# A change to a kernel

A Trainium2 kernel in raw Bass for eight cores. Each change is traced through the code before it is run; then its result is given, and at the end why.

## The reference

~~~python
import jax, jax.numpy as jnp
from jax import lax
import numpy as np
D_MODEL = 2048
BATCH = 8
SEQ = 2048
DEPTH = 4
CHUNK = 64
QBLK = 128
EPS = 1e-6
A_HEADS = 8
A_NOPE = 128
A_ROPE = 64
A_VDIM = 128
A_QLORA = 512
A_KVLORA = 256
ROPE_THETA = 10000.0
B_HEADS = 8
B_HDIM = 128
B_PREV = 8
B_BAND = (B_PREV + 1) * CHUNK
REL_CLIP = 128
SG_WIDTH = D_MODEL
SG_GROUPS = 8
SG_LEN = 128
A_WIDTH = A_HEADS * A_VDIM
B_WIDTH = B_HEADS * B_HDIM
AB_WIDTH = A_WIDTH + B_WIDTH
AB_IN = A_QLORA + A_KVLORA + A_ROPE + 3 * B_WIDTH + AB_WIDTH
N_EVEN = (DEPTH + 1) // 2
N_ODD = DEPTH // 2
kernel_name = "hybrid_mla_bandattn_gmlp_sandwich_adaln"
def rmsnorm(x, g):
    xf = x.astype(jnp.float32)
    y = xf * lax.rsqrt(jnp.mean(xf * xf, axis=-1, keepdims=True) + EPS)
    return y.astype(x.dtype) * g
def layernorm(x, g, b):
    xf = x.astype(jnp.float32)
    mu = jnp.mean(xf, axis=-1, keepdims=True)
    var = jnp.mean(jnp.square(xf - mu), axis=-1, keepdims=True)
    return ((xf - mu) * lax.rsqrt(var + EPS)).astype(x.dtype) * g + b
def rope(x, pos):
    half = x.shape[-1] // 2
    freqs = ROPE_THETA ** (-jnp.arange(half, dtype=jnp.float32) / half)
    ang = pos[:, None] * freqs[None, :]
    cos = jnp.cos(ang)[:, None, :].astype(x.dtype)
    sin = jnp.sin(ang)[:, None, :].astype(x.dtype)
    x1, x2 = x[..., :half], x[..., half:]
    return jnp.concatenate([x1 * cos - x2 * sin, x1 * sin + x2 * cos], axis=-1)
def chunk_causal_attention(q, k, v):
    bsz, s_len, h, dk = q.shape
    nb = s_len // QBLK
    scale = dk ** -0.5
    qb = q.reshape(bsz, nb, QBLK, h, dk).swapaxes(0, 1)
    kchunk = jnp.arange(s_len) // CHUNK
    def one(args):
        qi, i = args
        s = jnp.einsum('bqhd,bkhd->bhqk', qi, k, preferred_element_type=jnp.float32) * scale
        qchunk = (i * QBLK + jnp.arange(QBLK)) // CHUNK
        mask = kchunk[None, :] <= qchunk[:, None]
        p = jax.nn.softmax(jnp.where(mask, s, -jnp.inf), axis=-1)
        return jnp.einsum('bhqk,bkhd->bqhd', p.astype(v.dtype), v)
    o = lax.map(one, (qb, jnp.arange(nb)))
    return o.swapaxes(0, 1).reshape(bsz, s_len, h, v.shape[-1])
def chunk_band_attention(q, k, v, rel_table):
    bsz, s_len, h, d = q.shape
    nc = s_len // CHUNK
    scale = d ** -0.5
    pad = ((0, 0), (B_PREV * CHUNK, 0), (0, 0), (0, 0))
    kp = jnp.pad(k, pad)
    vp = jnp.pad(v, pad)
    rel = (B_PREV * CHUNK + jnp.arange(CHUNK))[:, None] - jnp.arange(B_BAND)[None, :]
    bias = rel_table[:, jnp.clip(rel, -REL_CLIP, REL_CLIP) + REL_CLIP].astype(jnp.float32)
    def one(i):
        qi = lax.dynamic_slice_in_dim(q, i * CHUNK, CHUNK, axis=1)
        kb = lax.dynamic_slice_in_dim(kp, i * CHUNK, B_BAND, axis=1)
        vb = lax.dynamic_slice_in_dim(vp, i * CHUNK, B_BAND, axis=1)
        s = jnp.einsum('bqhd,bkhd->bhqk', qi, kb, preferred_element_type=jnp.float32) * scale + bias[None]
        valid = (i - B_PREV) * CHUNK + jnp.arange(B_BAND) >= 0
        p = jax.nn.softmax(jnp.where(valid[None, None, None, :], s, -jnp.inf), axis=-1)
        return jnp.einsum('bhqk,bkhd->bqhd', p.astype(vb.dtype), vb)
    o = lax.map(one, jnp.arange(nc))
    return o.swapaxes(0, 1).reshape(bsz, s_len, h, d)
def mla_band_mixer(h, w_in, g_q, w_uq, g_kv, w_ukv, rel_table, w_out, pos):
    bsz, s_len, _ = h.shape
    z = h @ w_in
    o1 = A_QLORA
    o2 = o1 + A_KVLORA
    o3 = o2 + A_ROPE
    o4 = o3 + B_WIDTH
    o5 = o4 + B_WIDTH
    o6 = o5 + B_WIDTH
    cq, ckv, kr, bq, bk, bv, gate = jnp.split(z, [o1, o2, o3, o4, o5, o6], axis=-1)
    q = (rmsnorm(cq, g_q) @ w_uq).reshape(bsz, s_len, A_HEADS, A_NOPE + A_ROPE)
    q = jnp.concatenate([q[..., :A_NOPE], rope(q[..., A_NOPE:], pos)], axis=-1)
    kv = (rmsnorm(ckv, g_kv) @ w_ukv).reshape(bsz, s_len, A_HEADS, A_NOPE + A_VDIM)
    kr = rope(kr[:, :, None, :], pos)
    k = jnp.concatenate([kv[..., :A_NOPE], jnp.broadcast_to(kr, (bsz, s_len, A_HEADS, A_ROPE))], axis=-1)
    oa = chunk_causal_attention(q, k, kv[..., A_NOPE:]).reshape(bsz, s_len, A_WIDTH)
    shp = (bsz, s_len, B_HEADS, B_HDIM)
    ob = chunk_band_attention(bq.reshape(shp), bk.reshape(shp), bv.reshape(shp), rel_table)
    ob = ob.reshape(bsz, s_len, B_WIDTH)
    y = jnp.concatenate([oa, ob], axis=-1) * jax.nn.silu(gate)
    return y @ w_out
def spatial_gating_mixer(h, w_in, ln_g, ln_b, w_s, b_s, w_out):
    bsz, s_len, _ = h.shape
    u, v, gate = jnp.split(h @ w_in, 3, axis=-1)
    v = layernorm(v, ln_g, ln_b)
    n = s_len // SG_LEN
    dg = SG_WIDTH // SG_GROUPS
    v = v.reshape(bsz, n, SG_LEN, SG_GROUPS, dg)
    cpos = jnp.arange(SG_LEN) // CHUNK
    mask = cpos[None, :] <= cpos[:, None]
    ws = jnp.where(mask[None], w_s, jnp.zeros((), w_s.dtype))
    sv = jnp.einsum('gij,bnjgd->bnigd', ws, v) + b_s.T[:, :, None]
    y = u * sv.reshape(bsz, s_len, SG_WIDTH) * jax.nn.silu(gate)
    return y @ w_out
def setup_inputs(seed: int = 0) -> dict:
    key = jax.random.key(seed)
    ks = jax.random.split(key, 20)
    f32 = jnp.float32
    nrm = lambda k, shp, s: jax.random.normal(k, shp, f32) * s
    return {
        "x": nrm(ks[0], (BATCH, SEQ, D_MODEL), 1.0),
        "c": nrm(ks[1], (BATCH, D_MODEL), 1.0),
        "w_mod": nrm(ks[2], (DEPTH, D_MODEL, 3 * D_MODEL), 0.5 * D_MODEL ** -0.5),
        "b_mod": nrm(ks[3], (DEPTH, 3 * D_MODEL), 0.01),
        "g_pre": 1.0 + nrm(ks[4], (DEPTH, D_MODEL), 0.05),
        "g_post": 1.0 + nrm(ks[5], (DEPTH, D_MODEL), 0.05),
        "ab_w_in": nrm(ks[6], (N_EVEN, D_MODEL, AB_IN), D_MODEL ** -0.5),
        "a_g_q": 1.0 + nrm(ks[7], (N_EVEN, A_QLORA), 0.05),
        "a_w_uq": nrm(ks[8], (N_EVEN, A_QLORA, A_HEADS * (A_NOPE + A_ROPE)), A_QLORA ** -0.5),
        "a_g_kv": 1.0 + nrm(ks[9], (N_EVEN, A_KVLORA), 0.05),
        "a_w_ukv": nrm(ks[10], (N_EVEN, A_KVLORA, A_HEADS * (A_NOPE + A_VDIM)), A_KVLORA ** -0.5),
        "b_rel_bias": nrm(ks[11], (N_EVEN, B_HEADS, 2 * REL_CLIP + 1), 0.5),
        "ab_w_out": nrm(ks[12], (N_EVEN, AB_WIDTH, D_MODEL), AB_WIDTH ** -0.5),
        "sg_w_in": nrm(ks[13], (N_ODD, D_MODEL, 3 * SG_WIDTH), D_MODEL ** -0.5),
        "sg_ln_g": 1.0 + nrm(ks[14], (N_ODD, SG_WIDTH), 0.05),
        "sg_ln_b": nrm(ks[15], (N_ODD, SG_WIDTH), 0.01),
        "sg_w_s": nrm(ks[16], (N_ODD, SG_GROUPS, SG_LEN, SG_LEN), 0.5 * SG_LEN ** -0.5),
        "sg_b_s": 1.0 + nrm(ks[17], (N_ODD, SG_GROUPS, SG_LEN), 0.05),
        "sg_w_out": nrm(ks[18], (N_ODD, SG_WIDTH, D_MODEL), SG_WIDTH ** -0.5),
    }
def reference(x, c, w_mod, b_mod, g_pre, g_post, ab_w_in, a_g_q, a_w_uq, a_g_kv, a_w_ukv,
              b_rel_bias, ab_w_out, sg_w_in, sg_ln_g, sg_ln_b, sg_w_s, sg_b_s, sg_w_out):
    pos = jnp.arange(x.shape[1], dtype=jnp.float32)
    cs = jax.nn.silu(c)
    for l in range(DEPTH):
        mod = cs @ w_mod[l] + b_mod[l]
        shift, scale, gate = jnp.split(mod[:, None, :], 3, axis=-1)
        h = rmsnorm(x, g_pre[l]) * (1 + scale) + shift
        i = l // 2
        if l % 2 == 0:
            y = mla_band_mixer(h, ab_w_in[i], a_g_q[i], a_w_uq[i], a_g_kv[i], a_w_ukv[i],
                               b_rel_bias[i], ab_w_out[i], pos)
        else:
            y = spatial_gating_mixer(h, sg_w_in[i], sg_ln_g[i], sg_ln_b[i], sg_w_s[i],
                                     sg_b_s[i], sg_w_out[i])
        x = x + gate * rmsnorm(y, g_post[l])
    return x
~~~

## The kernel

This version passes the check below. Parts that the changes do not touch are left out, as marked.

~~~python
import numpy as np
from contextlib import ExitStack
import concourse.bass as bass
import concourse.mybir as mybir
from concourse.bass_utils import run_bass_kernel_spmd
F32 = mybir.dt.float32
BF16 = mybir.dt.bfloat16
AF = mybir.ActivationFunctionType
ALU = mybir.AluOpType
S = 2048
D = 2048
DEPTH = 4
# ... lines 13 to 30 left out
def _merge(d, s):
    for k, v in s.items():
        if d.get(k, 0) < v:
            d[k] = v
class Prog:
# ... lines 36 to 55 left out
    def _publish(self, r, w, wp, key, val):
        for t in r:
            if t.r.get(key, 0) < val:
# ... lines 59 to 65 left out
        for t in wp:
# ... lines 67 to 71 left out
            else:
                if t.w.get(key, 0) < val:
                    t.w[key] = val
    def op(self, eng, fn, r=(), w=(), wp=(), sig=True, dma=False):
# ... lines 76 to 79 left out
        wp = [u for t in wp for u in (t, *t.al)]
        mine = ()
        if eng != "pe":
            xs = [t for t in (*r, *w, *wp) if t.psum]
            if xs:
# ... lines 85 to 88 left out
                for t in xs:
                    for d_ in (t.w, t.r, t.pr):
                        for k, v in d_.items():
                            if k != eng and waits.get(k, 0) < v:
                                waits[k] = v
                own = waits.get(eng)
# ... lines 95 to 114 left out
        elif xs:
            ownv = max([t.ow[1] for t in xs if t.ow[0] == eng], default=0)
            for t in r:
                ownv = max(ownv, t.w.get(eng, 0))
            for t in w:
                if not t.psum:
                    ownv = max(ownv, t.w.get(eng, 0), t.r.get(eng, 0))
            for t in wp:
                ownv = max(ownv, t.r.get(eng, 0))
                if not t.closed:
                    ownv = max(ownv, t.pr.get(eng, 0))
# ... lines 126 to 129 left out
        if dma:
# ... lines 131 to 134 left out
            if self.dval[q][slot] > 0:
                waits[key] = max(waits.get(key, 0), self.dval[q][slot])
# ... lines 137 to 162 left out
    def emit(self, eng, e):
        seen = {}
        for waits, fn, inc in self.stream[eng]:
            for k, v in waits.items():
                if seen.get(k, 0) >= v:
# ... lines 168 to 174 left out
def build(depth=DEPTH):
# ... lines 176 to 210 left out
    with es:
# ... lines 212 to 214 left out
        G = [RG[r][:, 0:32768].rearrange("p (k t) -> p k t", t=2048) for r in range(2)]
# ... lines 216 to 245 left out
        def gt(r, ks, ts_):
            return [GT[r][k][t] for k in ks for t in ts_]
# ... lines 248 to 299 left out
        def dma(q, o, i, r=(), w=(), wp=()):
            P.op(q, lambda e: e.dma_start(out=o, in_=i), r=r, w=w, wp=wp, dma=True)
        def dmaT(o, i, r=(), w=(), wp=()):
            P.op("sp", lambda e: e.dma_start_transpose(out=o, in_=i), r=r, w=w, wp=wp, dma=True)
# ... lines 304 to 318 left out
        def wload(view, src, toks, behind=()):
            dma("pool", view, src.rearrange("(k p) c -> p k c", p=128), r=behind, w=toks)
        def strip_rows(v):
            return v.rearrange("(j c) -> j c", c=512).unsqueeze(1).to_broadcast([4, 32, 512])
        class Mods:
# ... lines 324 to 335 left out
            def load(self):
                if self.nl < len(self.loads) and self.nl < self.nop // self.nkc + len(self.bufs):
                    (l, k), j, kc = self.loads[self.nl]
                    buf, toks = self.bufs[self.nl % len(self.bufs)]
                    c0 = k * 2048 + j * 512
                    wload(buf.rearrange("p (k c) -> p k c", c=512), w_mod[l, kc * 128:(kc + self.nkc) * 128, c0:c0 + 512], toks)
                    self.nl += 1
                    self.at.append(self.clock)
            def op(self):
# ... lines 345 to 354 left out
                buf, toks = self.bufs[n % len(self.bufs)]
                if j == 0 and kc == 8:
                    dma("sp", self.rt, strip_rows(b_mod[l, k * 2048:(k + 1) * 2048]), w=self.rtt)
                w = buf[:, q * 512:(q + 1) * 512]
                sc = ccol_t[:, kc:kc + 1]
                if kc == 0:
                    ts("dve", acc[:], w, sc, None, ALU.mult, None, r=toks + [c_t], w=[acc_t])
                else:
                    stt("dve", acc[:], w, sc, acc[:], ALU.mult, ALU.add, r=toks + [c_t, acc_t], w=[acc_t])
# ... lines 364 to 376 left out
            def fin(self, b):
# ... lines 378 to 385 left out
                if j == 3:
                    if k:
                        dma("sp", acc[:], strip_rows(g_pre[l] if k == 1 else g_post[l]), w=[acc_t])
                    self.row = (l, k, self.clock + (self.lag if k else 0))
            def finish(self):
# ... lines 391 to 399 left out
                dma("sp", MODROW[l, k].rearrange("(j c) -> j c", c=512), rt[0:128:32, :], r=rtt, w=[MR_t[l][k]])
# ... lines 401 to 403 left out
        def consts():
            dma("sp", ccol_t[:], ccol[:, :], wp=[c_t])
            dma("sp", crep_t[:], crep[:, :], wp=[c_t])
# ... lines 407 to 412 left out
        def xbuf(t, hx):
# ... lines 414 to 418 left out
            return G[hx][:, 8 * k:8 * k + 8, 1024:1536].bitcast(F32), gt(hx, range(8 * k, 8 * k + 8), range(8, 12))
# ... lines 420 to 422 left out
        def load_ab(l):
            dma("sp", Rf(A_KB, 8), rep_row(MODROW[l, 1]), r=[MR_t[l][1]], w=RT(A_KB, 8))
            dma("sp", Rf(B_KB, 8), rep_row(MODROW[l, 0]), r=[MR_t[l][0]], w=RT(B_KB, 8))
# ... lines 426 to 430 left out
        def h_shift(x, xt, ht, htt, hr, t):
            tt("dve", b3(ht), x, b3(Rf(B_KB, 8)), ALU.add, r=xt + RT(B_KB, 8), w=htt)
            dmaT(G[hr][:, :, tile(t)], ht, r=htt, w=gt(hr, T16, [t]))
        def load_tile(t, hx, Xcur):
            x, xt = xbuf(t, hx)
            dma("sp", x, b3(Xcur[tile(t), :]), r=[X_t[id(Xcur)][t]], w=xt)
        def boundary(l, yr, ym, wout, corder, Xcur, Xnext, last, begun=None, odd=False, mid=None):
# ... lines 438 to 440 left out
            def chain_a(t):
# ... lines 442 to 446 left out
                act(G[yr][:, :, tile(t)], ps.rearrange("p (k c) -> p k c", c=128), AF.Square, r=pt, w=s_ + gt(yr, T16, [t]), accum=st[:, c:c + 1])
# ... lines 448 to 450 left out
                dma("sp", b3(Xnext[tile(t), :]), x, r=xt, w=[X_t[id(Xnext)][t]])
# ... lines 452 to 456 left out
            def chain_last(t):
# ... lines 458 to 467 left out
                for cg in range(4):
# ... lines 469 to 472 left out
                    dma("sp", b3(Xnext[tile(t), cg * 512:(cg + 1) * 512]), xv, r=xt, wp=[X_t[id(Xnext)][t]])
            if odd:
                loadx(0)
            dma("sp", Rf(0, 8), rep_row(MODROW[l, 2]), r=[MR_t[l][2]], w=RT(0, 8))
            loadx(1)
            for t in range(16):
# ... lines 479 to 481 left out
                for u, cgs in (((0, (0, 1)), (1, (0, 1)), (0, (2, 3))) if t == 0 else ((1, (2, 3)),) if t == 1 else ((t, corder),)) if begun else ((t, corder),):
                    for cg in cgs:
                        for n in range(begun.get(cg, 0) if begun and u == 0 else 0, 16):
# ... lines 485 to 507 left out
        def load_lowrank_rows(i):
            dma("sp", Wf(28, 2), rep_row(a_g_q[i]), w=WT(28, 2))
            dma("sp", Wf(30, 1), rep_row(a_g_kv[i]), w=WT(30, 1))
        def load_lowrank_rest(i):
            wload(Wb(0, 10).rearrange("p (k c) -> p k c", c=320), ab_w_in[i, :, 512:832], WT(0, 10))
            for kc in range(4):
                dma("pool", Wb(12 + kc, 1).rearrange("p (h c) -> p h c", c=64),
                    a_w_uq[i, kc * 128:(kc + 1) * 128, :].rearrange("p (h c) -> p h c", c=192)[:, :, 128:192], w=WT(12 + kc, 1))
        def cq_tile(t, hr, yr, wcq, wcqt, late=None, split=None):
# ... lines 517 to 520 left out
            sgt = gt(yr, [ch], range(4 * q, 4 * q + 4))
            if split is not None:
                sg, sgt = Wb(16 + k, 1), WT(16 + k, 1)
            def one(kc):
                mm(bank(b), G[hr][:, kc, tile(t)], wcq[:, kc, :], kc == 0, kc == 15, r=[GT[hr][kc][t]] + wcqt(kc), w=[PS_t[b]], sig=(kc == 15))
            def put():
                dmaT(G[yr][:, 12:16, tile(t)], sg, r=sgt, w=gt(yr, range(12, 16), [t]))
# ... lines 528 to 542 left out
        def ckv_pass(hr, yr):
            Y = G[yr]
# ... lines 545 to 554 left out
            def ckv(t):
                b = nb()
                for kc in range(16):
                    mm(bank(b)[:, 0:320], G[hr][:, kc, tile(t)], Wb(0, 10)[:, kc * 320:(kc + 1) * 320], kc == 0, kc == 15,
                       r=[GT[hr][kc][t]] + WT(0, 10), w=[PS_t[b]], sig=(kc == 15))
# ... lines 560 to 573 left out
            def qr(t):
# ... lines 575 to 589 left out
                dmaT(Y[:, 4:12, tile(t)], sv, r=svt, w=gt(yr, range(4, 12), [t]))
# ... lines 591 to 593 left out
        def even_layer(i, l, hr, mods, lowrank, wout, first_x):
            yr = 1 - hr
            H, Y = G[hr], G[yr]
# ... lines 597 to 599 left out
            def ldg(n):
                a = 16 + 8 * (n % 2) if n < 8 else 16 + 4 * (n % 2)
                wload(Wb(a, 4).rearrange("p (k c) -> p k c", c=128), w_in[:, 3904 + n * 128:4032 + n * 128], WT(a, 4))
            def ldw(n):
                if n < 8:
                    a = 16 + 8 * (n % 2)
                    wload(Wb(a + 4, 1).rearrange("p (k c) -> p k c", c=128), a_w_uq[i, :, n * 192:n * 192 + 128], WT(a + 4, 1))
                    wload(Wb(a + 5, 1).rearrange("p (k c) -> p k c", c=256), a_w_ukv[i, :, n * 256:(n + 1) * 256], WT(a + 5, 1))
                else:
                    m, p = n - 8, n % 2
                    for a, c0 in ((4 * p, 832), (8 + 4 * p, 1856)):
                        wload(Wb(a, 4).rearrange("p (k c) -> p k c", c=128), w_in[:, c0 + m * 128:c0 + (m + 1) * 128], WT(a, 4))
            def ldv(p):
                wload(Wb(24, 8).rearrange("p (k c) -> p k c", c=256), w_in[:, 2880 + p * 256:2880 + (p + 1) * 256], WT(24, 8))
            def ldtb(m):
                a = 24 + 2 * (m % 2)
                v = Rf(a, 2)[:, 0:384]
                dma("sp", v, tb43[i, m], w=RT(a, 2))
# ... lines 618 to 669 left out
            def rhs_h(kc, tg):
                return H[:, kc, tg * 512:(tg + 1) * 512], gt(hr, [kc], range(4 * tg, 4 * tg + 4))
            def rhs_cq(kc, tg):
                return Y[:, 12 + kc, tg * 512:(tg + 1) * 512], gt(yr, [12 + kc], range(4 * tg, 4 * tg + 4))
            def rhs_ckv(kc, tg):
                return Y[:, 8 + kc, tg * 512:(tg + 1) * 512], gt(yr, [8 + kc], range(4 * tg, 4 * tg + 4))
            def tgs(tg):
                return slice(tg * 512, (tg + 1) * 512)
            def gate_fill(n, tg):
# ... lines 679 to 681 left out
                for j in range(4):
                    for kc in range(16):
                        def f(b, last, t=4 * tg + j, j=j, kc=kc):
                            mm(bank(b)[:, j * 128:(j + 1) * 128], H[:, kc, tile(t)], wv[:, kc, :], kc == 0, kc == 15,
                               r=gt(hr, [kc], [t]) + WT(a, 4), w=[PS_t[b]], sig=last)
                        items.append((f, 0.26))
                def done(b):
# ... lines 689 to 692 left out
                    later.append([3, b, lambda: stt("dve", Y[:, yc[n], tgs(tg)], th, 1.0, bank(b), ALU.add, ALU.mult, r=[PS_t[b]] + tht,
                                                    w=gt(yr, [yc[n]], range(4 * tg, 4 * tg + 4))), (n, tg)])
# ... lines 695 to 700 left out
            def vbuf(n):
                p = n % 2
                if n >= 8 and (n - 8) % 4 < 2:
                    c0 = 14 * 2048 + 2064 * p
                    lin = gt(yr, [14, 15], T16) + [GX_t[yr]]
# ... lines 706 to 728 left out
            def va_fill(n, tg, eng="dve"):
# ... lines 730 to 733 left out
                for j in range(4):
                    for kc in range(2):
                        def f(b, last, j=j, kc=kc):
                            t = 4 * tg + j
                            lv, lt = Y[:, 8 + kc, tile(t)], gt(yr, [8 + kc], [t])
# ... lines 739 to 747 left out
            def vb_fill(p, t2):
                wv = Wb(24, 8).rearrange("p (k c) -> p k c", c=256)
                items = []
                for j in range(2):
                    for kc in range(16):
                        def f(b, last, j=j, kc=kc):
                            t = 2 * t2 + j
                            mm(bank(b)[:, j * 256:(j + 1) * 256], H[:, kc, tile(t)], wv[:, kc, :], kc == 0, kc == 15,
                               r=gt(hr, [kc], [t]) + WT(24, 8), w=[PS_t[b]], sig=last)
# ... lines 757 to 812 left out
            def load_wout(cg):
                wload(H[:, :, tgs(cg)], ab_w_out[i, :, tgs(cg)], gt(hr, T16, range(4 * cg, 4 * cg + 4)))
# ... lines 815 to 817 left out
            MB = Mods(mods[1], 1, [(RG[yr][:, Yb + 512 * k:Yb + 512 * k + 512], gt(yr, [12], range(4 * k, 4 * k + 4))) for k in range(4)],
                      RG[yr][:, Yb + 2048:Yb + 3072], gt(yr, [13], range(8)), RG[yr][:, Yb + 3072:Yb + 4096].bitcast(F32), gt(yr, [13], range(8, 16)), 4)
# ... lines 820 to 844 left out
            def s_stage(x):
# ... lines 846 to 852 left out
                if n < 8:
# ... lines 854 to 856 left out
                    mm(ps, Y[:, kc, tile(kt)], Y[:, rc, qs], False, True, r=gt(yr, [kc], [kt]) + gt(yr, [rc], range(4 * g, 4 * g + 4)), w=[PS_t[b]], sig=True)
# ... lines 858 to 896 left out
            def fin(n, g, pr):
# ... lines 898 to 912 left out
                if (n, g) in half:
                    dmaT(Y[:, yc[n], tgs(g)].rearrange("p (t d) -> p t d", d=128), sv, r=svt, w=gt(yr, [yc[n]], range(4 * g, 4 * g + 4)))
# ... lines 915 to 1004 left out
        def wv_load(i, cg, behind=()):
            a = 16 * (cg % 2)
            wload(Wb(a, 16).rearrange("p (k c) -> p k c", c=512), sg_w_in[i, :, 2048 + cg * 512:2048 + (cg + 1) * 512], WT(a, 16), behind)
        def odd_layer(i, l, hr, mods, next_wcq):
            yr = 1 - hr
            H, Y = G[hr], G[yr]
# ... lines 1011 to 1031 left out
            def setup(part):
# ... lines 1033 to 1041 left out
                dma("sp", lng, lng_col[:, i * 16:(i + 1) * 16], w=lt)
                dma("sp", lnb, lnb_col[:, i * 16:(i + 1) * 16], wp=lt)
                dma("pool", raw, sg_w_s[i].rearrange("g i j -> i g j"), w=rawt)
                dma("sp", bsr, rep_row(sg_b_s[i]), w=bsrt)
# ... lines 1046 to 1055 left out
            def v_tile(cg, t):
# ... lines 1057 to 1059 left out
                for kc in range(16):
                    mm(bank(b), H[:, kc, tile(t)], wv[:, kc, :], kc == 0, kc == 15, r=gt(hr, [kc], [t]) + WT(a, 16), w=[PS_t[b]], sig=(kc == 15))
                s_, stt_ = tmpb()
                act(s_, bank(b), AF.Copy, r=[PS_t[b]], w=stt_)
                dma("sp", VR[tile(t), cg * 512:(cg + 1) * 512], s_, r=stt_, wp=[VR_t[t]])
# ... lines 1065 to 1075 left out
            def v_load(t):
                a = 8 + 8 * (t % 2)
                dma("sp", Rf(a, 8), VR[tile(t), :], r=[VR_t[t]], w=RT(a, 8))
# ... lines 1079 to 1084 left out
            def mix(t):
                va = 24 + 4 * (t % 2)
                for q in range(4):
# ... lines 1088 to 1095 left out
                    for fc in fcs:
                        j = fc - 4 * q
                        src = bank(b)[:, j * 128:(j + 1) * 128]
                        if fc in late:
                            if tmp is None:
                                tmp, tmt = tmpb()
                            stt("dve", tmp[:, j * 128:(j + 1) * 128], src, lng[:, fc:fc + 1], E[:, fc, :], ALU.mult, ALU.add,
                                r=[PS_t[b]] + lt + Et, wp=tmt)
                        else:
                            stt("dve", Y[:, fc, tile(t)], src, lng[:, fc:fc + 1], E[:, fc, :], ALU.mult, ALU.add,
                                r=[PS_t[b]] + lt + Et, w=gt(yr, [fc], [t]))
                    if late:
                        j0, j1 = late[0] - 4 * q, late[-1] - 4 * q + 1
                        yv = Y[:, 4 * q + j0:4 * q + j1, tile(t)]
                        yt = gt(yr, late, [t])
# ... lines 1111 to 1115 left out
            def pair_load(pr):
                u, ut, g, gtt = pair_views(pr)
                wload(u, w_in[:, pr * 256:(pr + 1) * 256], ut)
                wload(g, w_in[:, 4096 + pr * 256:4096 + (pr + 1) * 256], gtt)
            def unit(fc, tg):
# ... lines 1121 to 1125 left out
                for b, wv, wt in ((bg, g, gtt), (bu, u, ut)):
                    for kc in range(16):
                        mm(bank(b), wv[:, kc, cs], H[:, kc, rs], kc == 0, kc == 15, r=gt(hr, [kc], range(4 * tg, 4 * tg + 4)) + wt, w=[PS_t[b]], sig=(kc == 15))
# ... lines 1129 to 1132 left out
                if nd:
                    yv = Y[:, fc, tg * 512:tg * 512 + nd * 128]
                    yt = gt(yr, [fc], range(4 * tg, 4 * tg + nd))
                    tt("pool", sg[:, 0:nd * 128], sg[:, 0:nd * 128], yv, ALU.mult, r=sgt + yt, w=sgt)
                tt("dve", Y[:, fc, rs], bank(bu), sg, ALU.mult, r=[PS_t[bu]] + sgt, w=gt(yr, [fc], ts_))
# ... lines 1138 to 1173 left out
            for p in range(12):
                steps = 16 if p < 4 else 8
                for s in range(steps):
                    if (p, s) == (3, 8):
                        tk["v"] = False
                    if p < 11 and s == (1 if p > 3 else 5 if p == 3 else 3):
                        next_weights(p)
                    if p < 4:
                        v_tile(p, s)
                        if (p, s) in SETUP:
                            setup(SETUP.index((p, s)))
                        if p == 3:
                            if s == 2:
                                v_load(0)
                                v_load(1)
                            if s >= 9 and s % 2 == 1:
                                v_norm((s - 9) // 2)
                                v_load((s - 9) // 2 + 2)
                                if s >= 11:
                                    mix((s - 11) // 2)
                                    state["mix"] += 1
                    else:
                        pr = p - 4
                        pump(p, s, True)
                        if p == 9 and s == 7:
                            wload(Rb(24, 16).rearrange("p (k c) -> p k c", c=512), sg_w_out[i, :, 1024:1536], RT(24, 16))
                        if pr < 7:
                            unit(2 * pr + s // 4, s % 4)
                        else:
                            unit(2 * pr + s % 2, s // 2)
                            if s == 0:
                                wload(Wb(0, 16).rearrange("p (k c) -> p k c", c=512), sg_w_out[i, :, 1536:2048], WT(0, 16))
                            if s % 2 == 1:
                                tg = s // 2
                                if tg < 2:
                                    wload(H[:, :, tg * 512:(tg + 1) * 512], sg_w_out[i, :, tg * 512:(tg + 1) * 512], gt(hr, T16, range(4 * tg, 4 * tg + 4)))
                                elif tg == 3 and next_wcq is not None:
                                    next_wcq(hr)
                        if state["mix"] < 16:
                            t = state["mix"]
                            if t + 1 < 16:
                                v_norm(t + 1)
                                if t + 3 < 16:
                                    v_load(t + 3)
                            mix(t)
                            state["mix"] += 1
                    pump(p, s)
                if p == 2:
                    if M.pend is not None:
                        M.fin(nb())
                    M.clock += M.lag
                    M.finish()
                    assert M.nop == M.nkc * M.nl
            assert not M.left(), M.left()
        def startup():
            hr, yr = 0, 1
            H = G[hr]
            consts()
            ident = Rf(0, 1)[:, 0:128]
            dma("sp", ident, ident_in[:, :], w=RT(0, 1))
            mc = Rf(1, 1)[:, 0:48]
            dma("sp", mc, mcol[:, :], w=RT(1, 1))
            csc = Rb(2, 1)[:, 0:16]
            cp("dve", csc, ccol_t[:], r=[c_t], w=RT(2, 1))
            xs = {}
            for t in range(16):
                if 8 <= t < 10:
                    c = 8 * (t - 8)
                    xs[t] = (H[:, c:c + 8, 1536:2048].bitcast(F32), gt(hr, range(c, c + 8), range(12, 16)))
                elif 10 <= t < 12:
                    a = 8 * (t - 9)
                    xs[t] = (b3(Rf(a, 8)), RT(a, 8))
                else:
                    k = (6, 7)[t] if t < 2 else t - 2 if t < 8 else t - 12
                    xs[t] = (b3(RG[yr][:, k * 4096:(k + 1) * 4096].bitcast(F32)), gt(yr, [2 * k, 2 * k + 1], T16))
            NF = 6
            A, B = ab_t[:, 0:16], ab_t[:, 16:32]
            WCQ = Rb(28, 16).rearrange("p (k c) -> p k c", c=512)
            junk, jt = Rb(4, 4), RT(4, 4)
            mq = [(0, 8, third, 4 * h, 4) for third in (1, 0) for h in range(4)]
# ... lines 1254 to 1278 stand in the diff
                if r0 + nr == 16:
                    o = (A if third else B)[:, c:c + nc_]
                    tt("dve", o, bank(7)[:, c0:c0 + nc_], mc[:, c0:c0 + nc_], ALU.add, r=[PS_t[7]] + RT(1, 1), wp=[ab_tok[third]])
                    if third:
                        stt("dve", o, o, 1.0, mc[:, 32 + c:32 + c + nc_], ALU.add, ALU.mult, r=[ab_tok[1]] + RT(1, 1), w=[ab_tok[1]])
            def loadx(t, after=()):
                x, xt = xs[t]
                dma("sp", x, b3(x_in[tile(t), :]), r=[X_t[id(x_in)][t]] + list(after), w=xt)
            def scale(t):
                x, xt = xs[t]
                c, s_ = newst()
                act(b3(junk), x, AF.Square, r=xt, w=s_ + jt, accum=st[:, c:c + 1])
                rs = rstd_of(c, s_, D)
                ts("dve", x, x, rs, None, ALU.mult, None, r=xt + s_, w=xt)
            ev = {"k": 0, "banks": (6, 7)}
            def turn(p, j):
                b = ev["banks"][ev["k"] % len(ev["banks"])]
                for q in range(2):
                    kc = 2 * j + q
                    for i in range(2):
                        x, xt = xs[2 * p + i]
                        o = bank(b)[:, (2 * q + i) * 128:(2 * q + i + 1) * 128]
                        src = x[:, kc // 2, (kc % 2) * 128:(kc % 2 + 1) * 128]
                        P.op("pe", lambda e, o=o, src=src: e.transpose(o, src, ident), r=xt + RT(0, 1), w=[PS_t[b]], sig=(q == 1 and i == 1))
                for q in range(2):
                    kc = 2 * j + q
                    o = H[:, kc, p * 256:(p + 1) * 256]
                    i_ = bank(b)[:, q * 256:(q + 1) * 256]
                    w = gt(hr, [kc], [2 * p, 2 * p + 1])
                    if ev["k"] % 2:
                        act(o, i_, AF.Identity, r=[PS_t[b]] + ab_tok, w=w, bias=B[:, kc:kc + 1], scale=A[:, kc:kc + 1])
                    else:
                        ts("dve", o, i_, A[:, kc:kc + 1], B[:, kc:kc + 1], ALU.mult, ALU.add, r=[PS_t[b]] + ab_tok, w=w)
                ev["k"] += 1
            def cq(t, b):
                return cq_tile(t, hr, yr, WCQ, lambda kc: RT(28 + kc, 1), split=b)
            for k in range(8):
                mod_load(k)
                if k == 5:
                    wload(WCQ, ab_w_in[0, :, 0:512], RT(28, 16))
            for t in range(NF):
                loadx(t)
            load_lowrank_rows(0)
            for t in range(NF):
                scale(t)
            first = [cq(t, t) for t in range(NF)]
# ... lines 1325 to 1332 stand in the diff
                    for p in range(NF // 2):
                        turn(p, j)
                        if j > j0 and j1 < 8:
                            for t in (2 * p, 2 * p + 1):
                                for _ in range(2):
                                    first[t][0].pop(0)()
                if j1 == 8:
                    scale(6)
                    scale(7)
                for t in range(NF):
                    while len(first[t][0]) > 16 - 2 * j1:
                        first[t][0].pop(0)()
                    if j1 == 8:
                        first[t][1]()
                if k1 == 12:
                    loadx(6, mbuf(14)[1][:1])
                    loadx(7, mbuf(15)[1][:1])
                    loadx(8)
                    loadx(9)
            ev.update(k=0, banks=range(6))
            for p in range(3, 9):
                c0 = cq(2 * p - 2, 6) if p > 3 else None
                c1 = cq(2 * p - 1, 7) if p > 3 else None
                for j in range(8):
                    if p < 8:
                        turn(p, j)
                    k = {0: 0, 1: 1}.get(j) if p == 3 else {2: 0, 4: 1}.get(j)
                    if k is not None and 2 * p + 2 + k < 16:
                        scale(2 * p + 2 + k)
                    if p > 3:
                        c = c0 if j < 4 else c1
                        for _ in range(4):
                            c[0].pop(0)()
                        if not c[0]:
                            c[1]()
                if p < 5:
                    loadx(2 * p + 6)
                    loadx(2 * p + 7)
                if p == 5:
                    load_lowrank_rest(0)
            dma("sp", Rf(0, 4), ropec[:, :], w=RT(0, 4))
            dma("sp", Rf(4, 4), ropes[:, :], w=RT(4, 4))
        def whole():
            startup()
            Xcur = x_in
            hr = 0
            for l in range(depth):
                yr = 1 - hr
                i = l // 2
                last = l + 1 == depth
                Xnext = out if last else XS[(l + 1) % 2]
                if l % 2 == 0:
                    mods = ([(l, 2)] + ([] if last else [(l + 1, 1)]), [] if last else [(l + 1, 0)])
                    if l:
                        late = []
                        rr["bank"] = 0
                        for t in range(16):
                            cq_tile(t, hr, yr, G[yr][:, :, 1536:2048], lambda kc: gt(yr, [kc], range(12, 16)), late)
                        for f in late:
                            f()
                        dma("sp", Rf(0, 4), ropec[:, :], w=RT(0, 4))
                        dma("sp", Rf(4, 4), ropes[:, :], w=RT(4, 4))
                    def wo(cg, n):
                        return G[hr][:, n, cg * 512:(cg + 1) * 512], gt(hr, [n], range(4 * cg, 4 * cg + 4))
                    begun = even_layer(i, l, hr, mods, lambda: ckv_pass(hr, yr), wo, lambda: load_tile(0, None, Xcur))
                    boundary(l, yr, YC, wo, (0, 1, 2, 3), Xcur, Xnext, last, begun, mid=None if last else lambda: wv_load(i, 0, [X_t[id(Xnext)][1]]))
                else:
                    mods = [(l, 2)] + ([] if last else [(l + 1, 1), (l + 1, 0)])
                    nw = None
                    if not last:
                        def nw(r):
                            wload(G[r][:, :, 1536:2048], ab_w_in[i + 1, :, 0:512], gt(r, T16, range(12, 16)))
                    odd_layer(i, l, hr, mods, nw)
                    if not last:
                        load_lowrank_rows(i + 1)
                    def wo(cg, n):
                        if cg < 2:
                            return G[hr][:, n, cg * 512:(cg + 1) * 512], gt(hr, [n], range(4 * cg, 4 * cg + 4))
                        if cg == 2:
                            return Rb(24 + n, 1), RT(24 + n, 1)
# ... lines 1413 to 1416 left out
                hr = yr
# ... lines 1418 to 1498 left out
~~~

## The check

Each version is built for the chip and then run in the instruction-level simulator with its race detector on. The run must end, and the outputs must be finite and agree with the reference within bounds. A version can fail by a data race, a semaphore race, a deadlock, NaN or inf, wrong values, a read of memory that it has not written, or a refusal by the build. The simulator fills memory that was never written with NaN and refuses most reads of bytes that still belong to an earlier tile. The race detector takes semaphore waits and drains, with what follows from them, as order. Queue order serves between TensorE's matmuls and transposes, except in the row-tile case below; on another engine it does not order a compute instruction's write after an earlier compute instruction's read, whatever the distance. It also counts as data races, when nothing orders them, two engines on one PSUM bank and 32-partition quadrant, reads included; two matmuls from different row tiles of one tiling mode into one bank and quadrant; and two Pool instructions in which different Q7 cores both read or both write the same 16 partitions, the cores being counted from each operand's start partition. A wait on an engine's compute instruction covers its earlier compute instructions. Most reads of SBUF or PSUM bytes last written under another tensor's name are refused, padding included.

## Change 1, to the kernel above

~~~diff
--- before.py
+++ after.py
@@ -1254,25 +1254,24 @@
             mq += [(c, 4, third, 8 * h, 8) for c in (8, 12) for third in (1, 0) for h in range(2)]
             def mbuf(k):
                 j = k % 8
+                if k < 4:
+                    return H[:, 4 * j:4 * j + 4, 1024:2048], gt(hr, range(4 * j, 4 * j + 4), range(8, 16))
                 if j < 4:
-                    return H[:, 4 * j:4 * j + 4, 1024:2048], gt(hr, range(4 * j, 4 * j + 4), range(8, 16))
+                    c, q = 8 * (j % 2), 2 + j // 2
+                    return H[:, c:c + 8, q * 512:(q + 1) * 512], gt(hr, range(c, c + 8), range(4 * q, 4 * q + 4))
                 v, toks = (Rb(8 * (j - 3), 8), RT(8 * (j - 3), 8)) if j < 6 else (Wb(8 * (j - 6), 8), WT(8 * (j - 6), 8))
-                return v.rearrange("p (k c) -> p k c", c=1024), toks
+                return v.rearrange("p (k c) -> p k c", c=1024 if k < 8 else 512), toks
             def mod_load(k):
                 c, nc_, third, r0, nr = mq[k]
                 buf, toks = mbuf(k)
                 src = w_mod[0, r0 * 128:(r0 + nr) * 128, third * 2048 + c * 128:third * 2048 + (c + nc_) * 128]
-                if nr == 4:
-                    wload(buf, src, toks)
-                else:
-                    for q in range(2):
-                        dma("pool", buf[:, :, q * 512:(q + 1) * 512], src[q * 512:(q + 1) * 512].rearrange("(k p) c -> p k c", p=128), **{"wp" if q else "w": toks})
+                wload(buf, src, toks)
             def cols(k):
                 c, nc_, third, r0, nr = mq[k]
                 buf, toks = mbuf(k)
                 c0 = 16 * (1 - third) + c
                 for q in range(nr):
-                    v = buf[:, q, :] if nr == 4 else buf[:, q % 4, (q // 4) * 512:(q // 4 + 1) * 512]
+                    v = buf[:, q, :]
                     for m in range(nc_):
                         mm(bank(7)[:, c0 + m:c0 + m + 1], v[:, m * 128:(m + 1) * 128], csc[:, r0 + q:r0 + q + 1], r0 + q == 0 and m == 0,
                            r0 + q == 15, r=toks + RT(2, 1), w=[PS_t[7]], sig=(q == nr - 1 and m == nc_ - 1), skip=True)
@@ -1325,8 +1324,8 @@
             for k0, k1, j0, j1 in ((0, 8, 0, 4), (8, 12, 4, 6), (12, 16, 6, 8)):
                 for k in range(k0, k1):
                     cols(k)
-                    if k + 8 < 16:
-                        mod_load(k + 8)
+                    for q in {1: (8,), 3: (9, 10, 11), 4: (12,), 5: (13,), 6: (14,), 7: (15,)}.get(k, ()):
+                        mod_load(q)
                     if k in (12, 13):
                         loadx(k - 2)
                 for j in range(j0, j1):
~~~

### Trace

1. The hunks, in order.
 - `mbuf`: k < 4 keeps `H[:, 4j:4j+4, 1024:2048]`. For k = 8..11 the buffer becomes `H[:, c:c+8, q*512:(q+1)*512]` with tokens `gt(hr, range(c, c+8), range(4*q, 4*q+4))`. For k = 12..15 the R and W buffers are viewed with c=512 instead of 1024.
 - `mod_load`: the two-DMA branch with `w` and `wp` goes, leaving one `wload` per k.
 - `cols`: the operand is always `buf[:, q, :]`.
 - The load schedule: `mod_load(k + 8)` after every `cols(k)` becomes a table: 1→8, 3→9,10,11, 4→12, 5→13, 6→14, 7→15.

2. Shapes. The first part of `mq`, `(0, 8, third, 4 * h, 4)` for two thirds and four h, gives k = 0..7 with nc_=8 and nr=4. The second, `(c, 4, third, 8 * h, 8)`, gives k = 8..15 with nc_=4 and nr=8. For k=0, `src` is 512 rows by 1024 columns, and `wload` rearranges it to [128, 4, 1024]; the buffer is [128, 4, 1024]. For k=8, `src` is 1024 by 512, giving [128, 8, 512]; the buffer `H[:, 0:8, 1024:1536]` is [128, 8, 512]. For k=12, j=4, `Rb(8, 8)` holds 4096 bf16 elements, which c=512 splits into [128, 8, 512]. For k=15, j=7, `Wb(8, 8)` splits likewise. All agree. The DMA has the same form as the existing WCQ load, [128, 16, 512] into R. At k=8 it makes 128 × 8 runs of 1 KiB, the same total as the two removed DMAs and half of WCQ's count.

3. Contents. Does `cols` read the block that belongs to its `csc` column? `wload` puts source row (k·128 + p) into block k of partition p, so `buf[:, q, :]` holds `w_mod` rows (r0+q)·128 + p. The matmul pairs it with `csc[:, r0 + q:r0 + q + 1]`. At k=9, r0=8: q=0 uses column 8 and q=7 uses column 15, where the last accumulation flag `r0 + q == 15` falls. The slices `m * 128` for m = 0..3 end at 512, the width of the block. For k=0, m reaches 7 and ends at 1024. The old two-half index is gone from writer and reader together. This closes.

4. Tokens of the new H buffers. j=0: c=0, q=2, columns 1024:1536, tiles 8..11. j=1: c=8, q=2, tiles 8..11. j=2: c=0, q=3, columns 1536:2048, tiles 12..15. j=3: c=8, q=3, tiles 12..15. A token covers one 128-column tile of one row, so each set covers exactly its bytes, and the four buffers are disjoint. No two of k = 8..11 share a token.

5. Are the old buffers finished with when the new loads overwrite them? Load 8 covers H rows 0..7, which belonged to k=0 (rows 0..3) and k=1 (rows 4..7). It is traced after `cols(1)`. Every matmul of `cols` names `r=toks + RT(2, 1)`, and the last has `sig=(q == nr - 1 and m == nc_ - 1)`, so reads by both k=0 and k=1 are on the tokens when load 8 claims them by `w`. Load 9 covers rows 8..15 (k=2 and 3) and is traced after `cols(3)`. Loads 10 and 11 cover columns 1536:2048 of rows 0..7 and 8..15, whose last readers are `cols(0..1)` and `cols(2..3)`, all earlier. Loading 8 after `cols(0)` would have been too early for rows 4..7; the table waits for k=1.

6. The R and W buffers. Load 12 reuses j=4 (`Rb(8, 8)`) after `cols(4)`, 13 reuses `Rb(16, 8)` after `cols(5)`, 14 `Wb(0, 8)` after `cols(6)`, and 15 `Wb(8, 8)` after `cols(7)`. WCQ is `Rb(28, 16)`, blocks 28..43, and `junk` is `Rb(4, 4)`; neither meets blocks 8..23. The tokens of these four are unchanged.

7. Is every load issued once, before its reader? The table names 8 through 15 once each, all at k ≤ 7. The first reader is `cols(8)`, in the second trip of the outer loop. For k = 8..15 `.get(k, ())` returns nothing, matching the old guard. The loop name `q` lives in `startup`; `cols`, `turn` and `mod_load`'s callees bind their own names, so nothing captures it.

8. Could the queue stall? On the Pool queue the order is loads 0..5, WCQ, 6, 7, then 8..15. Load 8 waits for `cols(1)`, which needs loads 0 and 1; load 9 waits for `cols(3)`, needing 2 and 3; load 12 waits for `cols(4)`. Each wait points to PE work that needs only earlier loads. The slot wait `waits[key] = max(..., self.dval[q][slot])` also points only to an earlier DMA of the queue. With fewer DMAs the slots rotate differently, but no wait points forward. No cycle exists on these lines.

9. Input tiles that share memory. `xs[8]` and `xs[9]` are H rows 0..7 and 8..15, columns 1536:2048, now exactly the buffers of k=10 and 11. `loadx(8)` and `loadx(9)` are traced under `if k1 == 12`, after `cols(10)` and `cols(11)`, and claim tiles 12..15 by `w=xt`, the same tokens. So they wait for those reads. `xs[10]` is `Rf(8, 8)`, claimed after `cols(12)` by `loadx(k - 2)`; `xs[11]` is `Rf(16, 8)`, after `cols(13)`. `loadx(6, mbuf(14)[1][:1])` still indexes the token list, `WT(0, 8)`; load 14 is already traced.

10. H columns from other writers. In the first phase `turn(p, j)` has p = 0..2 and writes columns 0..767; the early `cq` reads tiles 0..5. The modulation buffers begin at 1024. `turn(4, j)`, the first to write columns 1024:1280, runs long after `cols(15)`, and its `gt` tokens order it anyway.

11. Does dropping `wp` lose an order? The former second half was published as a partial write. One `w` write on all tokens now covers the whole buffer, and `cols` reads with those tokens. The Trainium skill's DMA page says an intermediate semaphore count does not tell which bytes have landed; a single DMA with its own slot value raises no question of two halves. The increment and wait code for slots is partly left out and not altered.

12. PSUM. Bank 7 still receives the `cols` in the order k = 0..15, with the first flag at `r0 + q == 0 and m == 0`. By the skill's PSUM page that clears the bits of the bank but not the data, and each group still finishes before the next starts. `turn` uses bank 7 only after `cols(7)`, `cols(11)` and `cols(15)`, where a group is complete and read out by `tt`. Nothing moved here.

13. Weighing. Shapes, block contents, tokens and load order all close. The riskiest new access is load 8 into `H[:, 0:8, 1024:1536]`, which crosses two old buffers; the entry `1: (8,)`, placed after `cols(1)`, with matching `gt` tokens, closes it. Next is `xs[8]` over the buffer of k=10, closed by the `k1 == 12` placement. The forecast is that the version passes.

Verdict before the run: it passes the check (chance of passing: 95 in 100).

### Result

The version passed the check.

## Why change 1 passed

A near version gave wrong values:

~~~text
output 0 (8, 2048, 2048): relative error 5.932e-02 (under 2e-2 is asked for); farthest at (7, 109, 303): -0.8154375553131104 for -2.0605640411376953
~~~

From that version to this one:

~~~diff
--- before.py
+++ after.py
@@ -1325,6 +1325,6 @@
                 for k in range(k0, k1):
                     cols(k)
-                    if k + 8 < 16:
-                        mod_load(k + 8)
+                    for q in {1: (8,), 3: (9, 10, 11), 4: (12,), 5: (13,), 6: (14,), 7: (15,)}.get(k, ()):
+                        mod_load(q)
                     if k in (12, 13):
                         loadx(k - 2)
~~~

The place most easily broken is a new buffer that spans two old ones. `mbuf(8)` is H rows 0..7, columns 1024:1536, while `mbuf(0)` and `mbuf(1)` hold rows 0..3 and 4..7 over 1024:2048; `mbuf(9)` lies over k=2 and 3 in the same way. The tokens impose the order in which the code issues accesses, so a load issued before a read is waited for by that read, and the read gets the new data. This rule comes from the code (`w=toks` in `wload`, `r=toks` in `cols`).

The table `{1: (8,), 3: (9, 10, 11), ...}` issues load 8 after `cols(1)` and load 9 after `cols(3)`. The near version's `mod_load(k + 8)` issued load 8 after `cols(0)` and load 9 after `cols(1)`. So `cols(1)`, `cols(2)` and `cols(3)` took w_mod blocks of k=8 and 9 for their m = 0..3. All three have third=1, so scale columns 0..3, features 0..511 of layer 0, were wrong but finite and ordered: relative error 5.932e-02, no race. That the farthest element, feature 303, lies in that range is no evidence for the cause: the wrong scale enters only `h`, and the reference's `h @ w_in` already sums over all features in layer 0. Loads 10 to 15 were already late enough there.

The trace in hindsight. The forecast was right. Step 5 decided it: it names the readers of both old buffers and says "Loading 8 after `cols(0)` would have been too early for rows 4..7", which is what the near version did; the same holds for load 9 after `cols(1)`, which that step leaves unsaid. Step 8's slot waits and step 11's slot counts rest on partly left-out lines; the pass settles them for the simulator. Whether the chip gives the same was not run.

To carry over. When a buffer ring is re-cut so that one new buffer overlaps two old ones, check that each reload is issued after the last reader of every old buffer it overlaps, since tokens keep the issued order even when it is wrong.
